# Final output store order on the sync queue and TensorE waits before the attention score products

A Trainium2 kernel in raw Bass, reviewed for correctness before it was run.

## The reference

~~~python
import math
import jax, jax.numpy as jnp
from jax import lax
import numpy as np
D_MODEL = 1024
BATCH = 1
SEQ = 2048
DEPTH = 1
CHUNK = 64
MIX_WIDTH = D_MODEL
ATTN_WIDTH = MIX_WIDTH // 2
SGU_WIDTH = MIX_WIDTH - ATTN_WIDTH
HEAD_DIM = 64
N_HEADS = ATTN_WIDTH // HEAD_DIM
KV_HEADS = 2
GQA_GROUP = N_HEADS // KV_HEADS
WINDOW = 128
WINDOW_CHUNKS = WINDOW // CHUNK
ROPE_THETA = 10000.0
SGU_BLOCK = 128
SGU_GROUPS = 4
SGU_GROUP_DIM = SGU_WIDTH // SGU_GROUPS
Q_DIM = N_HEADS * HEAD_DIM
KV_DIM = KV_HEADS * HEAD_DIM
IN_DIM = Q_DIM + 2 * KV_DIM + 2 * SGU_WIDTH
D_FF = int(math.ceil((8 * D_MODEL / 3) / 256) * 256)
NORM_EPS = 1e-6
NEG_INF = -1e30
kernel_name = "hymba_swa_sink_gmlp_sandwich_block"
def rms_norm(x, g):
    xf = x.astype(jnp.float32)
    y = xf * lax.rsqrt(jnp.mean(xf * xf, axis=-1, keepdims=True) + NORM_EPS)
    return (y * g.astype(jnp.float32)).astype(x.dtype)
def layer_norm(x, g, b):
    xf = x.astype(jnp.float32)
    mu = jnp.mean(xf, axis=-1, keepdims=True)
    var = jnp.mean(jnp.square(xf - mu), axis=-1, keepdims=True)
    y = (xf - mu) * lax.rsqrt(var + NORM_EPS)
    return (y * g.astype(jnp.float32) + b.astype(jnp.float32)).astype(x.dtype)
def rope_tables(seq_len, dtype):
    inv_freq = 1.0 / (ROPE_THETA ** (jnp.arange(0, HEAD_DIM, 2, dtype=jnp.float32) / HEAD_DIM))
    pos = jnp.arange(seq_len, dtype=jnp.float32)
    ang = pos[:, None] * inv_freq[None, :]
    return jnp.cos(ang).astype(dtype), jnp.sin(ang).astype(dtype)
def apply_rope(t, cos, sin):
    t1, t2 = jnp.split(t, 2, axis=-1)
    c = cos[None, :, None, :]
    s = sin[None, :, None, :]
    return jnp.concatenate([t1 * c - t2 * s, t2 * c + t1 * s], axis=-1)
def chunk_window(t):
    parts = []
    for s in range(WINDOW_CHUNKS - 1, -1, -1):
        if s == 0:
            parts.append(t)
        else:
            shifted = jnp.pad(t, ((0, 0), (s, 0), (0, 0), (0, 0), (0, 0)))[:, :-s]
            parts.append(shifted)
    return jnp.concatenate(parts, axis=2)
def window_sink_attention(q, k, v, sinks):
    B, S = q.shape[0], q.shape[1]
    n_chunks = S // CHUNK
    W = WINDOW_CHUNKS * CHUNK
    qc = q.reshape(B, n_chunks, CHUNK, KV_HEADS, GQA_GROUP, HEAD_DIM)
    kw = chunk_window(k.reshape(B, n_chunks, CHUNK, KV_HEADS, HEAD_DIM))
    vw = chunk_window(v.reshape(B, n_chunks, CHUNK, KV_HEADS, HEAD_DIM))
    scale = 1.0 / math.sqrt(HEAD_DIM)
    scores = jnp.einsum('bnqkgd,bnjkd->bnkgqj', qc, kw).astype(jnp.float32) * scale
    key_chunk = jnp.arange(n_chunks)[:, None] - (WINDOW_CHUNKS - 1 - jnp.arange(W) // CHUNK)[None, :]
    valid = (key_chunk >= 0)[None, :, None, None, None, :]
    scores = jnp.where(valid, scores, NEG_INF)
    sink = jnp.broadcast_to(
        sinks.astype(jnp.float32).reshape(KV_HEADS, GQA_GROUP)[None, None, :, :, None, None],
        scores.shape[:-1] + (1,))
    probs = jax.nn.softmax(jnp.concatenate([scores, sink], axis=-1), axis=-1)[..., :-1]
    out = jnp.einsum('bnkgqj,bnjkd->bnqkgd', probs.astype(v.dtype), vw)
    return out.reshape(B, S, N_HEADS * HEAD_DIM)
def spatial_gating(u, v, ln_g, ln_b, w_s, b_s):
    B, S = u.shape[0], u.shape[1]
    n_blocks = S // SGU_BLOCK
    vn = layer_norm(v, ln_g, ln_b).reshape(B, n_blocks, SGU_BLOCK, SGU_GROUPS, SGU_GROUP_DIM)
    pos_chunk = jnp.arange(SGU_BLOCK) // CHUNK
    mask = (pos_chunk[:, None] >= pos_chunk[None, :]).astype(w_s.dtype)
    w_masked = w_s * mask[None]
    gate = jnp.einsum('gij,bnjgc->bnigc', w_masked, vn) + jnp.transpose(b_s)[None, None, :, :, None]
    return u * gate.reshape(B, S, SGU_WIDTH)
def swiglu(h, w_gate, w_up, w_down):
    return (jax.nn.silu(h @ w_gate) * (h @ w_up)) @ w_down
def setup_inputs(seed: int = 0) -> dict:
    key = jax.random.key(seed)
    ks = jax.random.split(key, 18)
    f32 = jnp.float32
    def gain(k, n):
        return 1.0 + 0.05 * jax.random.normal(k, (DEPTH, n), f32)
    return {
        "x": jax.random.normal(ks[0], (BATCH, SEQ, D_MODEL), f32),
        "norm_mix_pre": gain(ks[1], D_MODEL),
        "norm_mix_post": gain(ks[2], D_MODEL),
        "w_in": jax.random.normal(ks[3], (DEPTH, D_MODEL, IN_DIM), f32) * D_MODEL ** -0.5,
        "attn_sinks": 0.5 * jax.random.normal(ks[4], (DEPTH, N_HEADS), f32),
        "sgu_ln_g": gain(ks[5], SGU_WIDTH),
        "sgu_ln_b": 0.02 * jax.random.normal(ks[6], (DEPTH, SGU_WIDTH), f32),
        "sgu_w": jax.random.normal(ks[7], (DEPTH, SGU_GROUPS, SGU_BLOCK, SGU_BLOCK), f32) * SGU_BLOCK ** -0.5,
        "sgu_b": 1.0 + 0.1 * jax.random.normal(ks[8], (DEPTH, SGU_GROUPS, SGU_BLOCK), f32),
        "norm_out_attn": gain(ks[9], ATTN_WIDTH),
        "norm_out_sgu": gain(ks[10], SGU_WIDTH),
        "w_out": jax.random.normal(ks[11], (DEPTH, MIX_WIDTH, D_MODEL), f32) * MIX_WIDTH ** -0.5,
        "norm_ffn_pre": gain(ks[12], D_MODEL),
        "norm_ffn_post": gain(ks[13], D_MODEL),
        "w_gate": jax.random.normal(ks[14], (DEPTH, D_MODEL, D_FF), f32) * D_MODEL ** -0.5,
        "w_up": jax.random.normal(ks[15], (DEPTH, D_MODEL, D_FF), f32) * D_MODEL ** -0.5,
        "w_down": jax.random.normal(ks[16], (DEPTH, D_FF, D_MODEL), f32) * D_FF ** -0.5,
    }
def reference(x, norm_mix_pre, norm_mix_post, w_in, attn_sinks, sgu_ln_g, sgu_ln_b,
              sgu_w, sgu_b, norm_out_attn, norm_out_sgu, w_out, norm_ffn_pre,
              norm_ffn_post, w_gate, w_up, w_down):
    B, S, _ = x.shape
    cos, sin = rope_tables(S, x.dtype)
    for l in range(DEPTH):
        h = rms_norm(x, norm_mix_pre[l])
        z = h @ w_in[l]
        o1 = Q_DIM
        o2 = o1 + KV_DIM
        o3 = o2 + KV_DIM
        o4 = o3 + SGU_WIDTH
        q = apply_rope(z[..., :o1].reshape(B, S, N_HEADS, HEAD_DIM), cos, sin)
        k = apply_rope(z[..., o1:o2].reshape(B, S, KV_HEADS, HEAD_DIM), cos, sin)
        v = z[..., o2:o3].reshape(B, S, KV_HEADS, HEAD_DIM)
        a_out = window_sink_attention(q, k, v, attn_sinks[l])
        g_in = jax.nn.gelu(z[..., o3:], approximate=False)
        s_out = spatial_gating(g_in[..., :SGU_WIDTH], g_in[..., SGU_WIDTH:],
                               sgu_ln_g[l], sgu_ln_b[l], sgu_w[l], sgu_b[l])
        mix = jnp.concatenate([rms_norm(a_out, norm_out_attn[l]),
                               rms_norm(s_out, norm_out_sgu[l])], axis=-1) @ w_out[l]
        x = x + rms_norm(mix, norm_mix_post[l])
        f = swiglu(rms_norm(x, norm_ffn_pre[l]), w_gate[l], w_up[l], w_down[l])
        x = x + rms_norm(f, norm_ffn_post[l])
    return x
_drawn_inputs = setup_inputs
def setup_inputs(seed=0):
    import zlib
    import numpy as np
    out = dict(_drawn_inputs(seed))
    spreads = {}
    factors = {'attn_sinks': 8.0, 'sgu_ln_g': 3.015, 'sgu_ln_b': 7.019}
    for name, (base, spread) in spreads.items():
        noise = np.random.default_rng([zlib.crc32(name.encode()), seed]).standard_normal(out[name].shape)
        drawn = base * np.exp(spread * noise) if base else spread * noise
        out[name] = __import__('jax').numpy.asarray(drawn.astype(out[name].dtype))
    for name, factor in factors.items():
        out[name] = (out[name] * factor).astype(out[name].dtype)
    return out
~~~

## The kernel before

This version passed the check below.

Parts that the change does not touch are left out, as marked.

~~~python
import numpy as np
import concourse.bass as bass
from concourse import mybir
F32 = mybir.dt.float32
F32R = mybir.dt.float32r
BF16 = mybir.dt.bfloat16
ALU = mybir.AluOpType
ACT = mybir.ActivationFunctionType
AX_X = mybir.AxisListType.X
P = 128
SEQ, D = 2048, 1024
KD = D // P
TILES = SEQ // P
HD, NH, KVH = 64, 8, 2
PAIRS = NH // KVH
AW = NH * HD
SW = 512
SG = SW // P
CH = 64
QKV = AW + 2 * KVH * HD
WIN = QKV + 2 * SW
DFF = 2816
BLK = 1024
NB = SEQ // BLK
BT = BLK // P
GW = 256
NG = DFF // GW
RAWS = 6
ENDS = 2
EPS = 1e-6
NEG = -1e30
def build_kernel(nc, x, w_in, w_out, w_gate, w_up, w_down, gain_in, gain_out, post_mix, pre_ffn,
                 post_ffn, sinks, ln_g, ln_b, sgu_wt, sgu_bt, rope, out):
    mix_d = nc.dram_tensor("mix_d", (SEQ, D), F32).ap()
    x1_d = nc.dram_tensor("x1_d", (SEQ, D), F32).ap()
    h2_d = nc.dram_tensor("h2_d", (P, 2, KD, SEQ), F32).ap()
    KB = 1024
    START = 16512
# ... lines 39 to 94 left out
    wd_lo = at("wd_lo", 136, [2, D], F32R)
    acc = at("acc", 144, [BT, D])
    th = [at(f"th{i}", 176 + 2 * i, [512]) for i in range(2)]
    sil = [at(f"sil{i}", 180 + 2 * i, [512]) for i in range(2)]
    prod = [at(f"prod{i}", 184 + 2 * i, [512]) for i in range(2)]
    postf = at("postf", 188, [D])
    x1r = [at(f"x1r{i}", 192 + 4 * i, [D]) for i in range(2)]
    x1e = at("x1e", 0, [BT, D])
    squares3 = at("squares3", 200, [D], BF16)
    place = [202.0]
    def small(name, *shape):
# ... lines 106 to 120 left out
    ssy, msy, rstdy = small("ssy", 2), small("msy", 2), small("rstdy", 2)
    ssf, msf, rstdf = small("ssf", BT), small("msf", BT), small("rstdf", BT)
    assert START + place[0] * KB <= nc.sbuf_usable_end
    T0 = nc.alloc_psum_tensor("T0", [P, 512], F32)
    T1 = nc.alloc_psum_tensor("T1", [P, 512], F32)
    S = nc.alloc_psum_tensor("S", [P, 2, 512], F32)
    ZA = nc.alloc_psum_tensor("ZA", [P, 2, 512], F32)
    ZB = nc.alloc_psum_tensor("ZB", [P, 2, 512], F32)
    T = [T0, T1]
    M = [ZA, ZB]
    GU = [ZA, ZB]
    DN = [T0[:, :], T1[:, :], S[:, 0, :], S[:, 1, :]]
# ... lines 133 to 143 left out
    h_hi_done, zqkv_full, zus_full = sem("h_hi_done"), sem("zqkv_full"), sem("zus_full")
    rope_mul, rot_done, v_done, k_done = sem("rope_mul"), sem("rot_done"), sem("v_done"), sem("k_done")
    gel_done, st6_done, mv_done, var_ready = sem("gel_done"), sem("st6_done"), sem("mv_done"), sem("var_ready")
    rstdv_ready, vhat_done, vn1_done, vn_ready = sem("rstdv_ready"), sem("vhat_done"), sem("vn1_done"), sem("vn_ready")
# ... lines 148 to 160 left out
    h2T_in = pair("h2T_in")
    gate_in, up_in, down_in = sem("gate_in"), sem("up_in"), sem("down_in")
    gu_hi_done, gate_split, up_split = sem("gu_hi_done"), sem("gate_split"), sem("up_split")
    wd_hi_done, wd_split = sem("wd_hi_done"), sem("wd_split")
# ... lines 165 to 167 left out
    acc_added = [sem(f"acc_added{i}") for i in range(4)]
    acc_zero, ssf_done, msf_ready, rstdf_ready = sem("acc_zero"), sem("ssf_done"), sem("msf_ready"), sem("rstdf_ready")
    yf_done, out_done, x1r_in, out_stored = sem("yf_done"), sem("out_done"), pair("x1r_in"), sem("out_stored")
    x1e_in = sem("x1e_in")
    end_done = sem("end_done")
    passed_pe, passed_dve, passed_sp, passed_pool = (sem(f"passed_{n}") for n in ("pe", "dve", "sp", "pool"))
    def rows(t):
        return bass.ds(t * P, P)
    def flat(ap):
        return ap.rearrange("p a n -> p (a n)")
# ... lines 178 to 181 left out
    def add_x1(e, s, done):
        if s < TILES - BT:
            e.wait_ge(x1r_in[s % 2], 16 * (s // 2 + 1))
            x1 = x1r[s % 2][:, :]
        else:
            e.wait_ge(x1e_in, 16)
            x1 = x1e[:, s % BT, :]
        e.wait_ge(yf_done, s + 1)
        e.tensor_tensor(acc[:, s % BT, :], acc[:, s % BT, :], x1, ALU.add).then_inc(done, 1)
    def use_h(k):
        return 3 * k + 1
# ... lines 193 to 204 left out
    PIECES = [(c, wq_hi, wq_lo, slice(0, QKV)) for c in range(KD)] + \
# ... lines 206 to 210 left out
    up_v = w_up.rearrange("(k p) n -> p k n", p=P)
    down_v = w_down.rearrange("(g f p) n -> g p f n", f=2, p=P)
    gate_raw = raw_a[:, :].rearrange("p (k n) -> p k n", k=KD)
    up_raw = raw_b[:, :].rearrange("p (k n) -> p k n", k=KD)
    down_raw = raw_a[:, :].rearrange("p (f n) -> p f n", f=2)
    block = nc.Block()
    with block:
        @block.sync
        def _(e):
# ... lines 220 to 253 left out
            tile(TILES - 2, 0, False)
            e.wait_ge(zus_full, TILES)
            for p in range(2):
                e.wait_ge(rot_done, 2 * TILES)
                e.wait_ge(t_full[1], use_q(TILES - 1, 1) + 1)
                e.dma_start(xres[p][:, :], x[p * P:(p + 1) * P, :]).then_inc(xres_in[p], 16)
            e.dma_start(postm[:, :], post_mix).then_inc(posts, 16)
            e.dma_start(pref[:, :], pre_ffn).then_inc(posts, 16)
            e.wait_ge(mixT_full, 2)
            e.dma_start(mixin[0][:, :], mix_d[2 * P:3 * P, :]).then_inc(mix_in[0], 16)
            tile(TILES - 1, 1, False)
            def load_mix(k, par):
                e.wait_ge(mixT_full, 2 * k - 2)
                e.dma_start(mixin[par][:, :], mix_d[rows(k), :]).then_inc(mix_in[par], 16)
            def h2_store(k, src=h2s):
                e.wait_ge(h2s_split, 2 * k + 2)
                passed(e, passed_sp)
                for c in range(2):
                    e.dma_start(h2_d[:, c, :, rows(k)], src[:, c, :, :].bitcast(F32)).then_inc(h2_out, 16)
            def tile2(j, par, before, last, more):
                k = 2 * j + par
                if more:
                    load_mix(k + 3, 1 - par)
                if last:
                    e.wait_ge(mm2_full, TILES)
                    load_h2T(0, 1, (0,))
                e.wait_ge(x1_done, k + 1)
                e.dma_start(x1_d[rows(k), :], xres[par][:, :]).then_inc(x1_out[par], 16)
                if before:
                    h2_store(k - 1)
                    if not last:
                        e.wait_ge(h2n_done, k)
                        passed(e, passed_sp)
                        e.wait_ge(x1_out[1 - par], 16 * (j + par))
                        passed(e, passed_sp)
                        e.dma_start(xres[1 - par][:, :], x[rows(k + 1), :]).then_inc(xres_in[1 - par], 16)
            def load_gate(n, g):
                if not isinstance(n, int) or n:
                    e.wait_ge(wd_split, n)
                e.dma_start(gate_raw, gate_v[:, :, bass.ds(g * GW, GW)]).then_inc(gate_in, 16)
            def load_up(n, g):
                if not isinstance(n, int) or n:
                    e.wait_ge(up_split, 2 * n)
                e.dma_start(up_raw, up_v[:, :, bass.ds(g * GW, GW)]).then_inc(up_in, 16)
            def load_down(n, g):
                e.wait_ge(gate_split, 2 * n + 2)
                e.dma_start(down_raw, down_v[bass.ds(g, 1), :, :, :].rearrange("g p f n -> (g p) f n")).then_inc(down_in, 16)
            def load_x1(s):
                if s >= 2:
                    e.wait_ge(out_done, s - 1)
                e.dma_start(x1r[s % 2][:, :], x1_d[rows(s), :]).then_inc(x1r_in[s % 2], 16)
            def load_h2T(b, h, parts=(0, 1)):
                for c in parts:
                    dst = (h2T_hi[h], h2T_lo[h])[c]
                    e.dma_start(dst[:, :, :].bitcast(F32), h2_d[:, c, :, b * BLK + h * 512:b * BLK + (h + 1) * 512])\
                        .then_inc(h2T_in[h], 16)
            tile2(0, 0, 0, 0, True)
            e.wait_ge(wout_split, KD)
            load_gate(0, 0)
            load_up(0, 0)
            tile2(0, 1, 1, 0, True)
            for p in range(2):
                e.wait_ge(mix_out[p], 16 * (TILES // 2))
            with e.Fori(1, TILES // 2 - 2) as j:
                for par in range(2):
                    tile2(j, par, 2, 0, True)
            tile2(TILES // 2 - 2, 0, 2, 0, True)
            tile2(TILES // 2 - 2, 1, 2, 0, False)
            e.wait_ge(h2_out, 32 * (TILES - 3))
            load_h2T(0, 0)
            tile2(TILES // 2 - 1, 0, 2, 0, False)
            tile2(TILES // 2 - 1, 1, 2, 1, False)
            e.wait_ge(h2n_done, TILES)
            for p in range(2):
                e.wait_ge(x1_out[p], 16 * (TILES // 2))
            load_h2T(0, 1, (1,))
            load_down(0, 0)
            h2_store(TILES - 1, h2s_end)
            e.wait_ge(h2_out, 32 * TILES)
            e.dma_start(postf[:, :], post_ffn).then_inc(post_in, 16)
            load_gate(1, 1)
            load_up(1, 1)
            for b in range(NB):
                with e.Fori(1 if b == 0 else 0, NG - 1) as g:
                    load_down(b * NG + g, g)
                    load_gate(b * NG + g + 1, g + 1)
                    load_up(b * NG + g + 1, g + 1)
                n = b * NG + NG - 1
                load_down(n, NG - 1)
                if b + 1 < NB:
                    load_x1(b * BT)
                    load_x1(b * BT + 1)
                    load_gate(n + 1, 0)
                    load_up(n + 1, 0)
                    e.wait_ge(gu_full[1], 2 * n + 1)
                    load_h2T(b + 1, 0)
                    e.wait_ge(gu_full[1], 2 * n + 2)
                    load_h2T(b + 1, 1)
                else:
                    e.wait_ge(gu_full[1], 2 * n + 1)
                    e.dma_start(x1e[:, :, :], x1_d[b * BLK:(b + 1) * BLK, :].rearrange("(t p) n -> p t n", p=P))\
                        .then_inc(x1e_in, 16)
                for t in range(BT):
                    s = b * BT + t
                    if s < TILES - ENDS:
                        e.wait_ge(out_done, s + 1)
                    else:
                        e.wait_ge(end_done, s + 1 - (TILES - ENDS))
                    e.dma_start(out[rows(s), :], acc[:, t, :]).then_inc(out_stored, 16)
                    if b + 1 < NB and t + 2 < BT:
                        load_x1(s + 2)
            e.wait_ge(out_stored, 16 * TILES)
        @block.gpsimd
        def _(e):
            e.memset(ident[:, :], 0.0).then_inc(id_zero, 1)
            e.memset(mhalf[:, :], -0.5).then_inc(pool_consts, 1)
            e.memset(pbias[:, :], NEG).then_inc(pool_consts, 1)
            e.memset(kA[0][:, :], 0.0).then_inc(pool_consts, 1)
            e.memset(vA[0][:, :], 0.0).then_inc(pool_consts, 1)
            e.wait_ge(id_zero, 1)
            e.affine_select(out=ident[:, :], in_=ident[:, :], compare_op=ALU.not_equal, fill=1.0,
                            base=0, pattern=[[-1, P]], channel_multiplier=1).then_inc(pool_consts, 1)
            e.wait_ge(pool_consts, 5)
            def rstd_x(m, par):
                e.wait_ge(msx_ready, m + 1)
                e.tensor_tensor(rstdx[:, par:par + 1], msx[:, par:par + 1], mhalf[:, 0:1],
                                ALU.pow).then_inc(rstdx_ready, 1)
            def tile(j, par, before, last, ahead):
                k = 2 * j + par
                e.wait_ge(rope_mul, 3 * k + 3)
                if before:
                    e.wait_ge(t_full[0], 3 * k)
                    e.wait_ge(t_full[1], 3 * k)
                qv = "p (kv i d) -> p kv i d"
                e.tensor_tensor(qrot[:, :].rearrange("p (i kv d) -> p kv i d", kv=KVH, d=HD),
                                ropeA[:, 0:AW].rearrange(qv, kv=KVH, d=HD),
                                ropeB[:, 0:AW].rearrange(qv, kv=KVH, d=HD), ALU.add).then_inc(rot_done, 1)
                e.tensor_tensor(krot[:, :], ropeA[:, AW:AW + P], ropeB[:, AW:AW + P],
                                ALU.add).then_inc(rot_done, 1)
                if not before:
                    e.wait_ge(consts, 16 * 7)
                    e.wait_ge(rot_done, 2)
                    passed(e, passed_pool)
                    e.memset(sgu_w[CH:P, :, 0:CH], 0.0).then_inc(pool_consts, 1)
                    e.wait_ge(pool_consts, 6)
                if ahead:
                    rstd_x(k + 2, par)
                e.wait_ge(var_ready, k + 1)
                e.tensor_tensor(rstdv[:, :], varm[:, :], mhalf[:, 0:1], ALU.pow).then_inc(rstdv_ready, 1)
# ... lines 403 to 421 left out
            over_tiles(e, tile2)
            for b in range(NB):
                e.wait_ge(mm2_full, TILES)
                if b == 0:
                    e.wait_ge(h2_out, 32 * TILES)
                else:
                    e.wait_ge(out_stored, 16 * b * BT)
                e.memset(acc[:, :, :], 0.0).then_inc(acc_zero, 1)
                for t in range(BT):
                    s = b * BT + t
                    e.wait_ge(msf_ready, s + 1)
                    e.tensor_tensor(rstdf[:, t:t + 1], msf[:, t:t + 1], mhalf[:, 0:1], ALU.pow).then_inc(rstdf_ready, 1)
                    if t >= 2:
                        add_x1(e, s - 2, out_done)
                if b + 1 < NB:
                    for s in range(b * BT + BT - 2, b * BT + BT):
                        add_x1(e, s, out_done)
        @block.scalar
        def _(e):
            def stats_x(m, j, par):
                e.wait_ge(x_in[par], 16 * (j + 1))
                e.activation(squares1[:, :], xt[par][:, :], ACT.Square,
                             accum_out=ssx[:, par:par + 1]).then_inc(ssx_done, 1)
                e.wait_ge(ssx_done, m + 1)
                e.activation(msx[:, par:par + 1], ssx[:, par:par + 1], ACT.Copy, scale=1.0 / D,
                             bias=EPS).then_inc(msx_ready, 1)
            def h_hi(par, use):
                for i in range(2):
                    e.wait_ge(t_full[i], use + 1)
                    e.activation(hT_hi[par][:, i * 512:(i + 1) * 512], T[i][:, :], ACT.Copy).then_inc(h_hi_done, 1)
            def tile(j, par, before, last, ahead):
                k = 2 * j + par
# ... lines 454 to 456 left out
                if before:
                    e.wait_ge(pv_done, k)
                e.activation(vB[:, :], ZA[:, 1, P:2 * P], ACT.Copy).then_inc(v_done, 1)
                e.activation(vA[par][0:CH, :], ZA[0:CH, 1, P:2 * P], ACT.Copy).then_inc(v_done, 1)
                e.activation(vA[1 - par][CH:P, :], ZA[CH:P, 1, P:2 * P], ACT.Copy).then_inc(v_done, 1)
                if ahead:
                    stats_x(k + 2, j + 1, par)
                e.wait_ge(t_full[0], use_q(k, last) + 1)
                e.activation(qT[:, :], T0[:, :], ACT.Copy).then_inc(t_drained[0], 1)
                if last:
                    wout_hi_parts(0, KD // 2)
# ... lines 468 to 475 left out
                for h in range(NH):
                    e.activation(probs[:, chunk(h)], S[:, h // PAIRS, chunk(h % PAIRS)],
                                 ACT.Exp, bias=mneg[:, h:h + 1], scale=HD ** -0.5,
                                 accum_out=den[:, h:h + 1]).then_inc(exp_done, 1)
                if last:
                    wout_hi_parts(KD // 2, KD // 2 + 2)
                e.wait_ge(t_full[0], use_p(k, last) + 1)
                e.activation(probsT[:, 0:512], T0[:, :], ACT.Copy).then_inc(t_drained[0], 1)
                if last:
                    wout_hi_parts(KD // 2 + 2, KD)
                    mix_hi(1, 1)
                e.wait_ge(sB_done, k + 1)
                e.activation(squares1[:, AW:D], sB[:, :], ACT.Square, accum_out=ss2[:, 1:2]).then_inc(ss2_done, 1)
                e.wait_ge(aO_done, k + 1)
                e.activation(squares1[:, 0:AW], aO[:, :], ACT.Square, accum_out=ss2[:, 0:1]).then_inc(ss2_done, 1)
                e.wait_ge(ss2_done, 2 * k + 2)
                e.activation(ms2[:, :], ss2[:, :], ACT.Copy, scale=1.0 / SW, bias=EPS).then_inc(ms2_ready, 1)
            def wout_hi_parts(first, end):
                if first == 0:
# ... lines 495 to 498 left out
                for c in range(first, end):
                    e.wait_ge(wout_in[c], 16)
                    e.activation(wout_hi[:, c, :], wout_raw[c][:, :], ACT.Copy,
                                 scale=gcol_out[:, c:c + 1]).then_inc(wout_hi_done, 1)
            def mix_hi(k, par):
                for i in range(2):
                    e.wait_ge(mixT_full, 2 * k + i + 1)
                    e.activation(mixT_hi[par][:, i * 512:(i + 1) * 512], T[i][:, :], ACT.Copy).then_inc(mixT_hi_done, 1)
            stats_x(0, 0, 0)
            e.wait_ge(gains_in, 16)
            for i in range(len(PIECES)):
                c, w, raw, hi, lo = piece(i)
                e.wait_ge(wraw_in[i % RAWS], 16 * (i // RAWS + 1))
                e.activation(hi, raw, ACT.Copy, scale=gcol_in[:, c:c + 1]).then_inc(win_hi_done, 1)
                if i == 1:
                    h_hi(0, 0)
# ... lines 515 to 518 left out
            def h2_hi(k, first, dst=h2s):
                if not first:
                    e.wait_ge(h2_out, 32 * k)
                for i in range(2):
                    e.wait_ge(h2T_full, 2 * k + i + 1)
                    e.activation(flat(dst[:, 0, 4 * i:4 * i + 4, :]), S[:, i, :], ACT.Copy).then_inc(h2s_hi_done, 1)
            def tile2(j, par, before, last, ahead):
                k = 2 * j + par
                if not last and before:
                    mix_hi(k + 1, 1 - par)
                e.wait_ge(mm2_full, k + 1)
                e.activation(squares2[:, :], flat(M[par][:, :, :]), ACT.Square,
                             accum_out=ssm[:, par:par + 1]).then_inc(ssm_done, 1)
                e.wait_ge(ssm_done, k + 1)
                e.activation(msm[:, par:par + 1], ssm[:, par:par + 1], ACT.Copy, scale=1.0 / D,
                             bias=EPS).then_inc(msm_ready, 1)
                if before:
                    h2_hi(k - 1, before == 1)
                e.wait_ge(x1_done, k + 1)
                e.activation(squares2[:, :], xres[par][:, :], ACT.Square,
                             accum_out=ssy[:, par:par + 1]).then_inc(ssy_done, 1)
                e.wait_ge(ssy_done, k + 1)
                e.activation(msy[:, par:par + 1], ssy[:, par:par + 1], ACT.Copy, scale=1.0 / D,
                             bias=EPS).then_inc(msy_ready, 1)
            def gate_up_hi(n, f):
                if not isinstance(n, int) or n:
                    e.wait_ge(gu_full[f], 2 * n)
                e.wait_ge(gate_in, 16 * n + 16)
                e.activation(gu_hi[f][:, 0], gate_raw[:, :, chunk(f)], ACT.Copy).then_inc(gu_hi_done, 1)
                e.wait_ge(up_in, 16 * n + 16)
                e.activation(gu_hi[f][:, 1], up_raw[:, :, chunk(f)], ACT.Copy).then_inc(gu_hi_done, 1)
            tile2(0, 0, 0, 0, True)
            tile2(0, 1, 1, 0, True)
            with e.Fori(1, TILES // 2 - 1) as j:
                for par in range(2):
                    tile2(j, par, 2, 0, True)
            gate_up_hi(0, 0)
            tile2(TILES // 2 - 1, 0, 2, 0, False)
            gate_up_hi(0, 1)
            tile2(TILES // 2 - 1, 1, 2, 1, False)
            def unit(n, q):
                h, f = q // 2, q % 2
                e.wait_ge(gu_full[f], 2 * n + h + 1)
                e.activation(th[f][:, :], GU[f][:, 0, :], ACT.Tanh, scale=0.5).then_inc(th_done, 1)
                e.wait_ge(gu_drained[f], 2 * n + h + 1)
                if q == 0 and (not isinstance(n, int) or n):
                    e.wait_ge(dn_full[3], 4 * n)
                e.activation(act_hi[:, f, h * 512:(h + 1) * 512], prod[f][:, :], ACT.Copy,
                             scale=0.5).then_inc(act_hi_done, 1)
            def down_hi(n):
                if not isinstance(n, int) or n:
                    e.wait_ge(dn_full[3], 4 * n)
                e.wait_ge(down_in, 16 * n + 16)
                e.activation(flat(wd_hi[:, :, :]), raw_a[:, :], ACT.Copy).then_inc(wd_hi_done, 1)
            def group(n, more=True):
                unit(n, 0)
                if isinstance(n, int) and n == 0:
                    h2_hi(TILES - 1, True, h2s_end)
                unit(n, 1)
                down_hi(n)
                unit(n, 2)
                if more:
                    gate_up_hi(n + 1, 0)
                unit(n, 3)
                if more:
                    gate_up_hi(n + 1, 1)
            group(0)
            for b in range(NB):
                with e.Fori(1 if b == 0 else 0, NG - 1) as g:
                    group(b * NG + g)
                n = b * NG + NG - 1
                group(n, b + 1 < NB)
                for t in range(BT):
                    s = b * BT + t
                    for i in range(2):
                        e.wait_ge(acc_added[(2 * t + i) % 4], 4 * n + (2 * t + i) // 4 + 1)
                    e.activation(squares3[:, :], acc[:, t, :], ACT.Square, accum_out=ssf[:, t:t + 1]).then_inc(ssf_done, 1)
                    e.wait_ge(ssf_done, s + 1)
                    e.activation(msf[:, t:t + 1], ssf[:, t:t + 1], ACT.Copy, scale=1.0 / D, bias=EPS).then_inc(msf_ready, 1)
        @block.vector
        def _(e):
            def norm_x(m, par):
                e.wait_ge(rstdx_ready, m + 1)
                if not isinstance(m, int) or m:
                    e.wait_ge(t_full[1], 1 if isinstance(m, int) and m == 1 else 3 * m - 4)
                e.tensor_scalar(xn[:, :], xt[par][:, :], rstdx[:, par:par + 1], None,
                                ALU.mult).then_inc(xn_done, 1)
            def h_lo(par, m):
                for i in range(2):
                    e.wait_ge(h_hi_done, 2 * m + i + 1)
                    half = slice(i * 512, (i + 1) * 512)
                    e.tensor_tensor(hT_lo[par][:, half], T[i][:, :], hT_hi[par][:, half].bitcast(F32),
                                    ALU.subtract).then_inc(t_drained[i], 1)
            def rope_products(m):
                e.wait_ge(zqkv_full, m + 1)
                if not isinstance(m, int) or m:
                    e.wait_ge(rot_done, 2 * m)
                z = flat(ZA[:, :, :])[:, 0:AW + P]
                c = cs[:, bass.ds(m, 1), :]
                e.tensor_tensor(ropeA[:, :].rearrange("p (h d) -> p h d", d=32), z.rearrange("p (h d) -> p h d", d=32),
                                c[:, :, 0:32].to_broadcast([P, 20, 32]), ALU.mult).then_inc(rope_mul, 1)
                zz = z.rearrange("p (h t d) -> p h t d", t=2, d=32)
                rb = ropeB[:, :].rearrange("p (h t d) -> p h t d", t=2, d=32)
                for a in range(2):
                    e.tensor_tensor(rb[:, :, a, :], zz[:, :, 1 - a, :],
                                    c[:, :, 32 + 32 * a:64 + 32 * a].to_broadcast([P, 10, 32]),
                                    ALU.mult).then_inc(rope_mul, 1)
            def tile(j, par, before, last, ahead):
                k = 2 * j + par
                if not last:
                    h_lo(1 - par, k + 1)
                e.wait_ge(t_full[1], use_q(k, last) + 1)
                e.tensor_copy(kB[:, :], T1[:, 0:P]).then_inc(k_done, 1)
                e.tensor_copy(kA[par][:, 0:CH], T1[:, 0:CH]).then_inc(k_done, 1)
                e.tensor_copy(kA[1 - par][:, CH:P], T1[:, CH:P]).then_inc(t_drained[1], 1)
                if last:
                    e.wait_ge(zus_full, TILES)
                    wout_lo_parts(0, 1)
                    mix_lo(0, 0)
                    wout_lo_parts(1, 2)
                e.wait_ge(s_full, k + 1)
                first_q = S[0:CH, :, :].rearrange("p a (h n) -> p (a h) n", n=P)[:, :, CH:P]
                if not before:
                    e.wait_ge(consts, 16 * 7)
                    e.tensor_scalar(first_q, first_q, pbias[0:CH, 0:1], None, ALU.add).then_inc(masked, 1)
# ... lines 644 to 659 left out
                e.wait_ge(mv_done, k + 1)
                e.tensor_scalar(varm[:, :], mv[:, 1:2], EPS, None, ALU.add).then_inc(var_ready, 1)
                if last:
                    wout_lo_parts(2, 3)
# ... lines 664 to 778 left out
            def scale_out(b, t):
                e.wait_ge(rstdf_ready, b * BT + t + 1)
                e.scalar_tensor_tensor(out=acc[:, t, :], in0=acc[:, t, :], scalar=rstdf[:, t:t + 1],
                                       in1=postf[:, :], op0=ALU.mult, op1=ALU.mult).then_inc(yf_done, 1)
            def group(n, b, end=False, more=True):
# ... lines 784 to 792 left out
                e.wait_ge(acc_zero, b + 1)
                for i in range(2 * BT):
                    t, d = i // 2, i % 2
                    if i == 4 and more:
                        gate_up_lo(n + 1, 1)
                    e.wait_ge(dn_full[i % 4], 4 * n + i // 4 + 1)
                    a = acc[:, t, d * 512:(d + 1) * 512]
                    e.tensor_tensor(a, DN[i % 4], a, ALU.add).then_inc(acc_added[i % 4], 1)
                    if end and i == 2:
# ... lines 802 to 804 left out
                if end:
                    scale_out(b, BT - 2)
                    if not more:
                        add_x1(e, TILES - 2, end_done)
                    scale_out(b, BT - 1)
                    if not more:
                        add_x1(e, TILES - 1, end_done)
            group(0, 0)
            for b in range(NB):
                with e.Fori(1 if b == 0 else 0, NG - 1) as g:
                    group(b * NG + g, b)
                group(b * NG + NG - 1, b, end=True, more=b + 1 < NB)
        @block.tensor
        def _(e):
# ... lines 819 to 842 left out
            def z_qkv(m, par, use):
                for i in range(2):
                    e.wait_ge(t_drained[i], use + 1)
                e.wait_ge(rope_mul, 3 * m)
                e.wait_ge(v_done, 3 * m)
                z_columns(ZA[:, 0, :], par, wq_hi, wq_lo, slice(0, AW))
                z_columns(ZA[:, 1, 0:2 * P], par, wq_hi, wq_lo, slice(AW, QKV)).then_inc(zqkv_full, 1)
            def mix_transposes(k, j, par):
                e.wait_ge(mix_in[par], 16 * (j + 1))
                if not isinstance(k, int) or k:
                    e.wait_ge(mixT_split, 2 * k)
                for i in range(2):
                    for c in range(4):
                        ins = e.transpose(T[i][:, chunk(c)], mixin[par][:, chunk(4 * i + c)], ident[:, :])
                    ins.then_inc(mixT_full, 1)
            def first_products(first, end):
                for c in range(first, end):
                    e.wait_ge(wout_split, c + 1)
                    for a in range(2):
                        w = slice(a * 512, (a + 1) * 512)
                        ins = three(M[0][:, a, :], mixT_hi[0][:, chunk(c)], mixT_lo[0][:, chunk(c)],
                                    wout_hi[:, c, w], wout_lo[:, c, w], c == 0, c == KD - 1)
                return ins
            def tile(j, par, before, last, ahead):
                k = 2 * j + par
                if not last:
                    h_transposes(k + 1, use_h(k))
                if before:
                    e.wait_ge(gel_done, k)
                    z_columns(ZB[:, 0, :], par, wg_hi, wg_lo, slice(0, SW))
                else:
                    z_first([(ZB[:, a, :], wg_hi, wg_lo, slice(a * SW, (a + 1) * SW)) for a in range(2)],
                            KD).then_inc(zus_full, 1)
                e.wait_ge(rot_done, 2 * k + 2)
                e.wait_ge(t_drained[0], use_q(k, last))
                for i in range(PAIRS):
                    ins = e.transpose(T0[:, chunk(i)], qrot[:, chunk(i)], ident[:, :])
                ins.then_inc(t_full[0], 1)
                e.wait_ge(t_drained[1], use_q(k, last))
                e.transpose(T1[:, 0:P], krot[:, :], ident[:, :]).then_inc(t_full[1], 1)
                if before:
                    z_columns(ZB[:, 1, :], par, wg_hi, wg_lo, slice(SW, 2 * SW)).then_inc(zus_full, 1)
                e.wait_ge(t_drained[0], use_q(k, last) + 1)
                e.wait_ge(t_drained[1], use_q(k, last) + 1)
                if last:
                    mix_transposes(0, 0, 0)
                if before:
                    e.wait_ge(aO_done, k)
                    e.wait_ge(sB_done, k)
                passed(e, passed_pe)
                for i in range(PAIRS):
                    for half, keys in enumerate((kA[par], kB)):
                        for kv in range(KVH):
                            r = slice(kv * HD, (kv + 1) * HD)
                            ins = e.matmul(S[half * CH:(half + 1) * CH, kv, chunk(i)],
                                           qT[r, i * P + half * CH:i * P + (half + 1) * CH], keys[r, :],
                                           start=True, stop=True)
                ins.then_inc(s_full, 1)
                if not last:
                    z_qkv(k + 1, 1 - par, use_h(k))
                else:
                    e.wait_ge(mixT_split, 2)
                    first_products(0, KD // 2)
                e.wait_ge(exp_done, 9 * k + 9)
                for i in range(2):
                    e.wait_ge(t_drained[i], use_p(k, last))
                    for c in range(4):
                        ins = e.transpose(T[i][:, chunk(c)], probs[:, chunk(4 * i + c)], ident[:, :])
                    ins.then_inc(t_full[i], 1)
                if not before:
                    e.wait_ge(pool_consts, 6)
                e.wait_ge(vn_ready, k + 1)
                for g in range(SG):
                    ins = e.matmul(S[:, 1, chunk(g)], sgu_w[:, g, :], vn[:, chunk(g)], start=True, stop=True)
                ins.then_inc(g_full, 1)
                e.wait_ge(t_drained[0], use_p(k, last) + 1)
                e.wait_ge(t_drained[1], use_p(k, last) + 1)
                e.wait_ge(v_done, 3 * k + 3)
                for h in range(NH):
                    kv = h // PAIRS
                    for half, vals in enumerate((vA[par], vB)):
                        ins = e.matmul(S[half * CH:(half + 1) * CH, 0, h * HD:(h + 1) * HD],
                                       probsT[:, h * P + half * CH:h * P + (half + 1) * CH],
                                       vals[:, kv * HD:(kv + 1) * HD], start=True, stop=True)
                ins.then_inc(pv_done, 1)
            e.wait_ge(pool_consts, 5)
            h_transposes(0, 0)
            for i in range(2):
                e.wait_ge(t_drained[i], 1)
            z_first([(ZA[:, 0, :], wq_hi, wq_lo, slice(0, AW)), (ZA[:, 1, 0:2 * P], wq_hi, wq_lo, slice(AW, QKV))],
                    0).then_inc(zqkv_full, 1)
            over_tiles(e, tile)
            def h2_transposes(k, first=False):
# ... lines 936 to 963 left out
            def group(n, b):
# ... lines 965 to 979 left out
                e.wait_ge(wd_split, n + 1)
                for i in range(2 * BT):
                    t, d = i // 2, i % 2
                    if i == 0:
                        e.wait_ge(act_split, 4 * n + 2)
                    if i == BT:
                        e.wait_ge(act_split, 4 * n + 4)
                    if not (isinstance(n, int) and n == 0 and i < 4):
# ... lines 988 to 994 left out
            group(0, 0)
            for b in range(NB):
                with e.Fori(1 if b == 0 else 0, NG - 1) as g:
                    group(b * NG + g, b)
# ... lines 999 to 1004 left out
def kernel(x, norm_mix_pre, norm_mix_post, w_in, attn_sinks, sgu_ln_g, sgu_ln_b, sgu_w, sgu_b,
# ... lines 1006 to 1023 left out
    args = {n: nc.dram_tensor(n, a.shape, mybir.dt.from_np(a.dtype), kind="ExternalInput").ap()
            for n, a in arrays.items()}
    out = nc.dram_tensor("out", (SEQ, D), F32, kind="ExternalOutput").ap()
# ... lines 1027 to 1030 left out
~~~

## The change

The last block's result tiles should leave for DRAM in the order in which they become ready. The Vector engine finishes tile 14 through `end_done`, while GpSimd is still adding the residual for tile 13, so the sync queue stores 14 before 13. TensorE also waits explicitly on `k_done`, the count of the key copies, before the score matmuls read `kA` and `kB`. The remaining edits only wrap long lines.

~~~diff
--- before.py
+++ after.py
@@ -296,9 +296,10 @@
                     e.wait_ge(up_split, 2 * n)
                 e.dma_start(up_raw, up_v[:, :, bass.ds(g * GW, GW)]).then_inc(up_in, 16)
             def load_down(n, g):
                 e.wait_ge(gate_split, 2 * n + 2)
-                e.dma_start(down_raw, down_v[bass.ds(g, 1), :, :, :].rearrange("g p f n -> (g p) f n")).then_inc(down_in, 16)
+                e.dma_start(down_raw, down_v[bass.ds(g, 1), :, :, :].rearrange("g p f n -> (g p) f n"))\
+                    .then_inc(down_in, 16)
             def load_x1(s):
                 if s >= 2:
                     e.wait_ge(out_done, s - 1)
                 e.dma_start(x1r[s % 2][:, :], x1_d[rows(s), :]).then_inc(x1r_in[s % 2], 16)
@@ -352,9 +353,12 @@
                 else:
                     e.wait_ge(gu_full[1], 2 * n + 1)
                     e.dma_start(x1e[:, :, :], x1_d[b * BLK:(b + 1) * BLK, :].rearrange("(t p) n -> p t n", p=P))\
                         .then_inc(x1e_in, 16)
-                for t in range(BT):
+                order = list(range(BT))
+                if b + 1 == NB:
+                    order[-3:] = [BT - 2, BT - 3, BT - 1]
+                for t in order:
                     s = b * BT + t
                     if s < TILES - ENDS:
                         e.wait_ge(out_done, s + 1)
                     else:
@@ -591,11 +595,13 @@
                 for t in range(BT):
                     s = b * BT + t
                     for i in range(2):
                         e.wait_ge(acc_added[(2 * t + i) % 4], 4 * n + (2 * t + i) // 4 + 1)
-                    e.activation(squares3[:, :], acc[:, t, :], ACT.Square, accum_out=ssf[:, t:t + 1]).then_inc(ssf_done, 1)
+                    e.activation(squares3[:, :], acc[:, t, :], ACT.Square,
+                                 accum_out=ssf[:, t:t + 1]).then_inc(ssf_done, 1)
                     e.wait_ge(ssf_done, s + 1)
-                    e.activation(msf[:, t:t + 1], ssf[:, t:t + 1], ACT.Copy, scale=1.0 / D, bias=EPS).then_inc(msf_ready, 1)
+                    e.activation(msf[:, t:t + 1], ssf[:, t:t + 1], ACT.Copy, scale=1.0 / D,
+                                 bias=EPS).then_inc(msf_ready, 1)
         @block.vector
         def _(e):
             def norm_x(m, par):
                 e.wait_ge(rstdx_ready, m + 1)
@@ -885,8 +891,9 @@
                 e.wait_ge(t_drained[0], use_q(k, last) + 1)
                 e.wait_ge(t_drained[1], use_q(k, last) + 1)
                 if last:
                     mix_transposes(0, 0, 0)
+                e.wait_ge(k_done, 2 * k + 2)
                 if before:
                     e.wait_ge(aO_done, k)
                     e.wait_ge(sB_done, k)
                 passed(e, passed_pe)
~~~

## The check

The check is the build for the chip, then a run in the instruction-level simulator with its race detector on. The run must end, and the outputs must be finite and agree with the reference within bounds. The ways it can end:

A. it passes
B. a data race: two accesses to the same memory (SBUF, PSUM or DRAM) that nothing orders, a PSUM bank conflict among them
C. a semaphore race: a wait that different increments can meet, or an increment or clear that is not ordered with a wait and can change what the wait sees
D. deadlock or hang: instructions wait on each other for ever, whether the build finds the cycle, the simulator stops, or the run times out
E. NaN or inf turns up in an output or on the way
F. wrong values: finite, but they differ from the reference by more than the check allows
G. a read of memory that was never written or still holds another tile's data, or an access out of bounds
H. the build refuses the kernel: no space, an operand or instruction that the hardware rules do not allow, or a check of the builder such as low-precision accumulation
I. the chip stops the program with an error

## The review, before the run

**Store order, last block.** With `BT = 8`, `order[-3:] = [BT - 2, BT - 3, BT - 1]` turns 5, 6, 7 into 6, 5, 7. Block 1 therefore stores t = 0, 1, 2, 3, 4, 6, 5, 7. Each tile is named once, so all 16 tiles of `out` are written. Block 0 keeps the plain order.

**Which semaphore each store waits on.** The choice goes by `s`, not by loop position.
- t = 6 gives s = 14, which is not below `TILES - ENDS` = 14, so it waits `end_done >= 1`.
- t = 5 gives s = 13, so it waits `out_done >= 14`.
- t = 7 gives s = 15, so it waits `end_done >= 2`.

**Counts.** GpSimd raises `out_done` eight times in block 0: six through `if t >= 2`, then two through the trailing loop. In block 1 it raises it six times, for s = 8 to 13, for a total of 14. Vector raises `end_done` twice, in `add_x1(e, TILES - 2, end_done)` and `add_x1(e, TILES - 1, end_done)`, in that order. Every wait can be met and none is met early. `end_done = 1` can only come from tile 14, and `out_done = 14` only after tile 13's add.

**New cycle through SP.** SP now blocks on tile 14 before it stores tile 13. Tile 14 needs `rstdf_ready >= 15`, `x1e_in` and `yf_done >= 15`.
- The `x1e` load was issued before the store loop.
- `rstdf_ready` comes from GpSimd, fed by `msf_ready` from ScalarE.
- In block 1 GpSimd's only wait on a store is `out_stored >= 128` at the start. Block 0's eight stores meet it.
- Nothing in this tail waits for tile 13's store, so there is no cycle.

**Data under the stores.** `acc[:, t, :]` is last written by the add that raises the semaphore its store waits for. No memset of `acc` follows block 1. `load_x1` inside the store loop runs only for `b + 1 < NB`, where the order did not change, so the `x1r` reuse is as before. The closing `e.wait_ge(out_stored, 16 * TILES)` is a total over all sixteen stores and does not depend on their order.

**New TensorE wait.** `e.wait_ge(k_done, 2 * k + 2)` meets two increments per tile in Vector's `tile`: the copy into `kB` and the copy into `kA[par][:, 0:CH]`. For k = 0 it needs 2, and for k = 15 it needs 32; both are reached exactly. The first tile, the looped tiles and the last tile share this code, so no trip skips an increment.

The third copy, into `kA[1 - par]`, raises `t_drained[1]` after the other two in Vector's queue. TensorE already waits for that count just above. The new wait therefore asks for work Vector issues earlier and adds no new dependence on TensorE.

In the last tile `mix_transposes(0, 0, 0)` now precedes the wait. It overwrites `T1`, but only after `t_drained[1]`, as before. Vector's three copies come before its `wout_lo_parts` and `mix_lo` there, so they do not need TensorE to go further.

Vector cannot write the next tile's `kB` early. It waits on `t_full[1]` for transposes that TensorE issues after these score matmuls. A later `k_done` increment thus cannot stand in for a missing one.

The register form `2 * k + 2` already appears in the same function for `rot_done`. `passed(e, passed_pe)` still follows all the waits.

**Formatting edits.** `load_down` and the two ScalarE activations for `ssf` and `msf` keep the same operands and increments. Shapes, dtypes, PSUM banks, written-memory state and arithmetic are unchanged.

**Least trusted place.** The `k_done` wait deserves the least trust, because some of the surrounding code is not shown and a hidden extra increment would loosen it. Even then `t_drained[1]` still orders the copies, as in the version that passed.

Chances: A 95%, B 1%, C 1%, D 1%, E 0.3%, F 0.5%, G 0.3%, H 0.7%, I 0.2%.

Forecast: A.

## The result

The version passed the check.

## Which parts matter

Each of these was run through the same check:

- the change without its part at lines 300 to 300 (from `e.dma_start(down_raw, down_v[bass.ds(g, 1), :, :, :].rearrange("g p f `) of the kernel before: passed the check
- the change without its part at lines 595 to 597 (from `e.activation(squares3[:, :], acc[:, t, :], ACT.Square, accum_out=ssf[:`) of the kernel before: passed the check
- the change without its part at lines 889 to 889 (from `if before:`) of the kernel before: passed the check

## Why

**Store order.** The new list makes block 1 store t = 0, 1, 2, 3, 4, 6, 5, 7. This is safe because each wait is chosen by tile number, in `if s < TILES - ENDS:`, and not by position in the loop. `TILES - ENDS` is 14.
- Tile 14 waits for `end_done` at 1. Vector first raises it in `add_x1(e, TILES - 2, end_done)`.
- Tile 13 waits for `out_done` at 14. GpSimd raises it eight times in block 0 and for s = 8 to 13 in block 1, so the fourteenth increment is tile 13's own add.
- Tile 15 waits for `end_done` at 2.

Each store reads `acc[:, t, :]` after the last write to that slice. Had the sixth store kept the wait of its position, `out_done` at 14, nothing in that wait would order tile 14's store against Vector's add: a race (not run).

**The wait SP now meets first.** SP blocks on tile 14 before it stores tile 13. In GpSimd's code the scale for tile 14, and then the one for tile 15, come before the add for tile 13. The line `if t >= 2:` adds `s - 2`, so tile 13 is added only on the trip t = 7. Vector scales tile 14 once `rstdf_ready` is 15 and then adds the residual from `x1e`. SP issued the `x1e` load before the store loop. None of these steps, as printed, waits for a store of block 1. GpSimd's `e.wait_ge(out_stored, 16 * b * BT)` asks for 128, which the eight stores of block 0 supply.

**The total.** Eight stores in each block give 256, which `e.wait_ge(out_stored, 16 * TILES)` expects. A list that dropped a tile would give at most 240 and hang SP (not run).

**The added TensorE wait.** `e.wait_ge(k_done, 2 * k + 2)` matches the two copies per tile that raise `k_done`. In Vector's code they stand before the third copy, which raises `t_drained[1]`, and TensorE already waits for that count a few lines above. The new wait thus asks for nothing issued later than what is already awaited.

Two slips would hang it (neither run):
- With `3 * k + 3`, TensorE would wait for 3 in the first tile while Vector had raised 2. After those copies Vector waits in `e.wait_ge(s_full, k + 1)`, and TensorE raises `s_full` only after its `k_done` wait.
- With the wait placed before the `krot` transpose, TensorE would wait for copies that themselves wait for that transpose's `t_full[1]`.

**What the runs decide.** The full version passed, so both edits terminate and give right values in the simulator. The version without the `k_done` wait also passed. The check therefore does not need the wait: the order it states was already accepted without it. The two formatting parts, each left out alone, changed nothing.

**What they leave open.** The store order was not left out alone. The kernel before has the plain order and passed, so both orders are acceptable, but no run shown measures whether the new one is faster. Which lines order the key copies when the wait is absent was not isolated. The `t_drained[1]` wait is the visible candidate, and some code between the engines is left out.

## On a chip

A simulator pass does not show that, on a chip, the completion of Vector's third copy implies that the two key copies before it have landed. The Trainium skill, on VectorE perf modes, warns that the pipeline drain is not a data-visibility fence for a dependent Vector instruction, though it does not measure this cross-engine case. By the code, the `k_done` wait states that dependence outright; no chip run is shown.

## The review in hindsight

The forecast was right. The step that decided the store order was "The choice goes by `s`, not by loop position", followed by the count of 14 `out_done` increments and two `end_done` increments. That tied each store to its own tile's add.

For the other edit the deciding step was that the new wait "asks for work Vector issues earlier and adds no new dependence on TensorE". With the count of two increments per tile it rules out a hang, a realistic danger of an added wait.

The review also said that if the new count were loosened, "`t_drained[1]` still orders the copies". The run without the `k_done` wait passed, which fits that statement. The check for a cycle named the links of the tail correctly. It could have added that GpSimd computes tile 15's scale before it adds tile 13, but nothing depended on that.

## What to carry to other kernels

When stores are reordered, check that each one's wait follows the tile it stores and not its place in the loop. Then look for anything that waits on a store that now comes later, and add up the final total. When a wait is added, count its increments per trip, and check whether the work that raises them needs the waiting engine to go past the wait; here it was issued no later than something the same engine already waits for. If the version without such a wait also passes, the wait was not needed for the simulator's check, which says nothing about a chip.
